# A change to a kernel

A Trainium2 kernel in Tile for eight cores. Each change is traced through the code before it is run; then its result is given, and at the end why.

## The reference

~~~python
import jax, jax.numpy as jnp
from jax import lax
import numpy as np
D_MODEL = 1024
BATCH = 1
SEQ = 512
DEPTH = 2
N_MIXERS = 2
RMS_EPS = 1e-6
GM_CHUNK = 128
GM_WIDTH = 2 * D_MODEL
GM_GROUPS = 8
GM_GROUP_DIM = GM_WIDTH // GM_GROUPS
RET_QK_DIM = 256
RET_HEADS = D_MODEL // RET_QK_DIM
RET_V_DIM = 2 * D_MODEL // RET_HEADS
RET_CHUNK = 128
ROPE_BASE = 10000.0
D_FF = 4 * D_MODEL
N_A = (DEPTH + 1) // 2
N_B = DEPTH // 2
kernel_name = "hybrid_gmlp_retention_trunk"
def rmsnorm(x, g):
    xf = x.astype(jnp.float32)
    y = xf * lax.rsqrt(jnp.mean(xf * xf, axis=-1, keepdims=True) + RMS_EPS)
    return (y * g.astype(jnp.float32)).astype(x.dtype)
def chunked_spatial_gating(xn, w_in, b_in, v_norm_g, w_s, b_s, w_out):
    B, S, _ = xn.shape
    nc = S // GM_CHUNK
    z = jax.nn.gelu(xn @ w_in + b_in)
    u, v = jnp.split(z, 2, axis=-1)
    v = rmsnorm(v, v_norm_g)
    v = v.reshape(B, nc, GM_CHUNK, GM_GROUPS, GM_GROUP_DIM)
    causal = jnp.tril(jnp.ones((GM_CHUNK, GM_CHUNK), dtype=bool))
    w = jnp.where(causal[None], w_s, 0.0)
    s = jnp.einsum('gts,bnsgc->bntgc', w, v) + b_s.T[:, :, None]
    s = s.reshape(B, S, GM_WIDTH)
    return (u * s) @ w_out
def rotary(t, cos, sin):
    t1, t2 = jnp.split(t, 2, axis=-1)
    return jnp.concatenate([t1 * cos - t2 * sin, t2 * cos + t1 * sin], axis=-1)
def retention(xn, w_in, head_norm_g, w_out):
    B, S, _ = xn.shape
    H, dk, dv, C = RET_HEADS, RET_QK_DIM, RET_V_DIM, RET_CHUNK
    nc = S // C
    f32 = jnp.float32
    proj = xn @ w_in
    q, k, v, g = jnp.split(proj, [H * dk, 2 * H * dk, 2 * H * dk + H * dv], axis=-1)
    q = q.reshape(B, S, H, dk).astype(f32)
    k = k.reshape(B, S, H, dk).astype(f32) * (dk ** -0.5)
    v = v.reshape(B, S, H, dv).astype(f32)
    pos = jnp.arange(S, dtype=f32)
    inv_freq = 1.0 / (ROPE_BASE ** jnp.linspace(0.0, 1.0, dk // 2, dtype=f32))
    ang = pos[:, None] * inv_freq[None, :]
    cos = jnp.cos(ang)[None, :, None, :]
    sin = jnp.sin(ang)[None, :, None, :]
    q = rotary(q, cos, sin)
    k = rotary(k, cos, sin)
    log_gamma = jnp.log(1.0 - 2.0 ** (-5.0 - jnp.arange(H, dtype=f32)))
    idx = jnp.arange(C, dtype=f32)
    diff = idx[:, None] - idx[None, :]
    inner_decay = jnp.where(diff >= 0, jnp.exp(log_gamma[:, None, None] * jnp.maximum(diff, 0.0)), 0.0)
    query_decay = jnp.exp(log_gamma[:, None] * (idx + 1.0))[None, :, :, None]
    key_decay = jnp.exp(log_gamma[:, None] * (C - 1.0 - idx))[None, :, :, None]
    chunk_decay = jnp.exp(log_gamma * C)[None, :, None, None]
    def to_chunks(t):
        return t.reshape(B, nc, C, H, t.shape[-1]).transpose(1, 0, 3, 2, 4)
    def step(state, qkv):
        qi, ki, vi = qkv
        scores = jnp.einsum('bhik,bhjk->bhij', qi, ki) * inner_decay
        o = jnp.einsum('bhij,bhjv->bhiv', scores, vi)
        o = o + jnp.einsum('bhik,bhkv->bhiv', qi * query_decay, state)
        state = state * chunk_decay + jnp.einsum('bhjk,bhjv->bhkv', ki * key_decay, vi)
        return state, o
    state0 = jnp.zeros((B, H, dk, dv), f32)
    _, o = lax.scan(step, state0, (to_chunks(q), to_chunks(k), to_chunks(v)))
    o = o.transpose(1, 0, 3, 2, 4).reshape(B, S, H, dv)
    o = rmsnorm(o, head_norm_g.reshape(H, dv)).reshape(B, S, H * dv)
    o = (o * jax.nn.silu(g.astype(f32))).astype(xn.dtype)
    return o @ w_out
def squared_relu_mlp(h, w1, w2):
    a = jax.nn.relu(h @ w1)
    return (a * a) @ w2
def setup_float32(seed: int = 0) -> dict:
    key = jax.random.key(0)
    ks = jax.random.split(key, 16)
    f32 = jnp.float32
    nrm = lambda k, shape, scale: jax.random.normal(k, shape, f32) * scale
    return {
        "x": nrm(ks[0], (BATCH, SEQ, D_MODEL), 1.0),
        "norm_mix_g": 1.0 + nrm(ks[1], (DEPTH, D_MODEL), 0.02),
        "norm_ffn_g": 1.0 + nrm(ks[2], (DEPTH, D_MODEL), 0.02),
        "a_w_in": nrm(ks[3], (N_A, D_MODEL, 2 * GM_WIDTH), D_MODEL ** -0.5),
        "a_b_in": nrm(ks[4], (N_A, 2 * GM_WIDTH), 0.02),
        "a_v_norm_g": 1.0 + nrm(ks[5], (N_A, GM_WIDTH), 0.02),
        "a_w_s": nrm(ks[6], (N_A, GM_GROUPS, GM_CHUNK, GM_CHUNK), GM_CHUNK ** -0.5),
        "a_b_s": 1.0 + nrm(ks[7], (N_A, GM_GROUPS, GM_CHUNK), 0.02),
        "a_w_out": nrm(ks[8], (N_A, GM_WIDTH, D_MODEL), GM_WIDTH ** -0.5),
        "b_w_in": nrm(ks[9], (N_B, D_MODEL, 2 * RET_HEADS * (RET_QK_DIM + RET_V_DIM)), D_MODEL ** -0.5),
        "b_head_norm_g": 1.0 + nrm(ks[10], (N_B, RET_HEADS * RET_V_DIM), 0.02),
        "b_w_out": nrm(ks[11], (N_B, RET_HEADS * RET_V_DIM, D_MODEL), (RET_HEADS * RET_V_DIM) ** -0.5),
        "mlp_w1": nrm(ks[12], (DEPTH, D_MODEL, D_FF), D_MODEL ** -0.5),
        "mlp_w2": nrm(ks[13], (DEPTH, D_FF, D_MODEL), D_FF ** -0.5),
        "final_norm_g": 1.0 + nrm(ks[14], (D_MODEL,), 0.02),
    }
def reference_float32(x, norm_mix_g, norm_ffn_g, a_w_in, a_b_in, a_v_norm_g, a_w_s, a_b_s, a_w_out,
              b_w_in, b_head_norm_g, b_w_out, mlp_w1, mlp_w2, final_norm_g):
    for i in range(DEPTH):
        h = rmsnorm(x, norm_mix_g[i])
        j = i // N_MIXERS
        if i % N_MIXERS == 0:
            h = chunked_spatial_gating(h, a_w_in[j], a_b_in[j], a_v_norm_g[j], a_w_s[j], a_b_s[j], a_w_out[j])
        else:
            h = retention(h, b_w_in[j], b_head_norm_g[j], b_w_out[j])
        x = x + h
        h = rmsnorm(x, norm_ffn_g[i])
        x = x + squared_relu_mlp(h, mlp_w1[i], mlp_w2[i])
    return rmsnorm(x, final_norm_g)
_drawn_inputs = setup_float32
def setup_float32(seed=0):
    import zlib
    import numpy as np
    out = dict(_drawn_inputs(seed))
    spreads = {}
    factors = {'a_b_in': 2.947,
     'a_v_norm_g': 16.573,
     'a_b_s': 18.127,
     'b_head_norm_g': 147.601,
     'final_norm_g': 23.462,
     'norm_ffn_g': 4.578}
    for name, (base, spread) in spreads.items():
        noise = np.random.default_rng([zlib.crc32(name.encode()), seed]).standard_normal(out[name].shape)
        drawn = base * np.exp(spread * noise) if base else spread * noise
        out[name] = __import__('jax').numpy.asarray(drawn.astype(out[name].dtype))
    for name, factor in factors.items():
        out[name] = (out[name] * factor).astype(out[name].dtype)
    return out
def setup_inputs():
    return {k: jnp.asarray(v).astype(jnp.bfloat16) for k, v in setup_float32(0).items()}
def reference(**inputs):
    out = reference_float32(**{k: v.astype(jnp.float32) for k, v in inputs.items()})
    return jax.tree.map(lambda v: v.astype(jnp.bfloat16), out)
~~~

## The kernel

This version passes the check below. Parts that the changes do not touch are left out, as marked.

~~~python
import numpy as np
import concourse.bass as bass
from concourse import mybir
from concourse import replica_groups as rg
G = [list(range(8))]
AF = mybir.ActivationFunctionType
ALU = mybir.AluOpType
AX = mybir.AxisListType
BF = mybir.dt.bfloat16
F32 = mybir.dt.float32
EPS = 1e-6
def input_shard_spec():
    c8 = ("core_a", "core_b", "hbm")
    return {
        "a_w_s": (None, c8, None, None),
        "a_b_s": (None, c8, None),
        "a_w_out": (None, c8, None),
        "b_w_out": (None, c8, None),
        "mlp_w1": (None, None, c8),
# ... lines 20 to 25 stand in the diff
    return np.asarray(a, np.float32).astype(ml_dtypes.bfloat16)
def _consts():
    f = np.float32
    inv = (1.0 / (f(10000.0) ** np.linspace(0.0, 1.0, 128, dtype=f))).astype(f)
    ang = np.arange(512, dtype=f)[:, None] * inv[None, :]
    cs = np.stack([np.cos(ang).T, np.sin(ang).T])
    lg = np.log(1.0 - 2.0 ** (-5.0 - np.arange(4, dtype=np.float64)))
    d = np.arange(512)[None, :] - np.arange(128)[:, None]
# ... lines 34 to 51 stand in the diff
    mm = nc.tensor.matmul
    V, S, P = nc.vector, nc.scalar, nc.gpsimd
    E = mybir.EngineType
    with tc.sbuf_pool(name="w", bufs=1) as wp, tc.sbuf_pool(name="act", bufs=1) as ap, \
            tc.sbuf_pool(name="rot", bufs=2) as rp, \
            tc.psum_pool(name="ps", bufs=6) as pp, tc.psum_pool(name="pss", bufs=2) as pq, \
            tc.manual_schedule(engines={E.PE, E.DVE, E.Activation, E.Pool, E.SP}):
        def ld(shape, src, name, dt=BF, eng=None, tag=None):
            t = wp.tile(shape, dt, name=name, tag=tag or name)
            (eng or nc.sync).dma_start(out=t[:], in_=src)
            return t
        def wld(src, name, tag=None):
            return ld([128, src.shape[0] // 128, src.shape[1]], src.rearrange("(k p) f -> p k f", p=128), name, tag=tag)
        x_d = ins["x"]
        aw = ins["a_w_in"][0]
        bw = ins["b_w_in"][0]
        xt = [None] * 4
        def ldx(c):
            xt[c] = ld([128, 1024], x_d[0, c * 128:(c + 1) * 128, :], f"xt{c}", tag=f"xt{c}")
# ... lines 71 to 79 stand in the diff
        mhalf = wp.tile([128, 4], F32, name="mhalf")
        V.memset(mhalf[:], -0.5)
        onesb = wp.tile([128, 128], BF, name="onesb")
        V.memset(onesb[:], 1.0)
        onesf = wp.tile([128, 128], F32, name="onesf")
        V.memset(onesf[:], 1.0)
        actw = wp.tile([128, 2], F32, name="actw")
        S.activation(actw[:], mhalf[:, 0:2], AF.Gelu_apprx_tanh)
        wv = wp.tile([128, 8, 256], BF, name="wv", tag="wv")
        for q in range(2):
            nc.sync.dma_start(out=wv[:, 4 * q:4 * q + 4, :], in_=aw[q * 512:(q + 1) * 512, bass.ds(pa + 2048, 256)].rearrange("(k p) f -> p k f", p=128))
        nc.sync.dma_start(out=grow[32:34, :], in_=ins["a_b_in"][0, bass.ds(pa, 256)].rearrange("(k p) -> k p", p=128))
        nc.sync.dma_start(out=grow[34:36, :], in_=ins["b_head_norm_g"][0].rearrange("(k p) -> k p", p=128))
        bvb = ld([128, 256], ins["a_b_in"][0, bass.ds(pa + 2048, 256)].partition_broadcast(128), "bvb")
        ldx(2)
        ldx(3)
        wu = wld(aw[:, bass.ds(pa, 256)], "wu", tag="wu")
        ws = ld([128, 128], ins["a_w_s"][0, 0], "ws")
        tri = ld([128, 128], tri_d[:, :], "tri")
        gvb = ld([128, 256], ins["a_v_norm_g"][0].partition_broadcast(128), "gvb")
        bs = ld([1, 128], ins["a_b_s"][0], "bs")
        xo = wp.tile([64, 1024], BF, name="xo")
        for h in range(2):
            nc.sync.dma_start(out=xo[h * 32:(h + 1) * 32, :], in_=x_d[0, bass.ds(ptk + h * 256, 32), :])
        pend = []
        def wpend(src, name, tag=None, parts=2):
            kn = src.shape[0] // 128
            t = wp.tile([128, kn, src.shape[1]], BF, name=name, tag=tag or name)
            r = src.rearrange("(k p) f -> p k f", p=128)
            st = kn // parts
            for q in range(parts):
# ... lines 111 to 113 left out
                pend.append(go)
            return t
        def load(n=1):
            for _ in range(n):
                if pend:
                    pend.pop(0)()
        wo = wld(ins["a_w_out"][0], "wo", tag="wo")
        w1, w2 = [None, None], [None, None]
        w1[0] = wpend(ins["mlp_w1"][0], "w1_0", parts=4)
        w2[0] = wpend(ins["mlp_w2"][0], "w2_0", parts=4)
        def mmps():
            return pp.tile([128, 512], F32, name="mmps")
        def smps():
            return pq.tile([128, 512], F32, name="smps")
        def bt(t):
            return t.unsqueeze(1).to_broadcast([128, 32, 8])
        def bb(t):
            return t.unsqueeze(2).to_broadcast([128, 32, 8])
        def two(t):
            return t.rearrange("p (b t) -> p b t", b=2)
        def buf_(shape, name, dt=BF):
            return ap.tile(shape, dt, name=name)
        gat = [[buf_([128, 256, 8], f"gat{i}{h}") for h in range(2)] for i in range(2)]
        gat.append(gat[0])
        rcv = [[buf_([128, 8, 256], f"rcv{i}{h}") for h in range(2)] for i in range(2)]
        rcv = rcv + rcv
        gvs = [buf_([128, 8, 2], f"gvs{h}", F32) for h in range(2)]
# ... lines 141 to 150 stand in the diff
                s = next(sems)
                inc = cc.remote_dma_broadcast_einops(dst, src, remote_sem=s, repeat="R p f -> S p R f")
                cc.wait_inc(s, inc, acquire=[dst])
            def alltoall(dst, src):
                s = next(sems)
                inc = cc.remote_dma_broadcast_einops(dst, src, remote_sem=s, rearrange="R p S f -> S p R f")
                cc.wait_inc(s, inc, acquire=[dst])
            def pairgather(dst, src):
                s = next(sems)
                for arm in tc.SwitchCoreId([E.Pool], n=128):
                    for x in range(2):
                        to = rg.get_cc_xor_peer_info(arm.logical, x)
                        cc.remote_dma(dst[:, arm.logical % 2, :, :], src, remote_sem=s, pid=to.peer_pid, routing_id=to.peer_routing_id, dma_engine_mask=to.peer_dma_mask)
                cc.wait_inc(s, 32, acquire=[dst])
            def gatherx(dst, x):
                allgather(dst[:].rearrange("p (r t) k -> p r (t k)", r=8), x[:].rearrange("p t k -> p (t k)"))
            for i in range(4):
# ... lines 168 to 174 stand in the diff
                    S.activation(junk[:], xt[c][:], AF.Square, accum_out=dst)
                else:
                    V.scalar_tensor_tensor(junk[:], xt[c][:], 1.0, xt[c][:], op0=ALU.mult, op1=ALU.mult, accum_out=dst)
            def rstat(ssq):
                rr = rp.tile([128, 2], F32, name="rr0")
                V.tensor_scalar(rr[:], ssq[:], 1.0 / 1024, EPS, op0=ALU.mult, op1=ALU.add)
                r0 = rp.tile([128, 2], F32, name="r0")
                P.tensor_tensor(r0[:], rr[:], mhalf[:, 0:2], op=ALU.pow)
                return r0
            def trans_mm(c):
                pt_ = pp.tile([128, 8, 128], BF, name="mmps")
                for k in range(8):
                    nc.tensor.transpose(pt_[:, k, :], xt[c][:, k * 128:(k + 1) * 128], eye[:])
                return pt_
            def trans_post(c, pt_, n):
                xT = xnT[c // 2][:, :, (c % 2) * 128:(c % 2) * 128 + 128]
                V.tensor_tensor(xT[:, 0:n, :], pt_[:, 0:n, :], gT[:, 0:n].unsqueeze(2).to_broadcast([128, n, 128]), op=ALU.mult)
                for k in range(n, 8):
                    S.activation(xT[:, k, :], pt_[:, k, :], AF.Copy, scale=gT[:, k:k + 1])
            def rowb(r0):
                dg = rp.tile([128, 2, 128], BF, name="dgo")
                for c in range(2):
# ... lines 197 to 203 stand in the diff
                psv = mmps()
                for c in range(2):
                    o = psv[:, c * 256:(c + 1) * 256]
                    for k in range(8):
                        mm(o, xnT[h][:, k, c * 128:(c + 1) * 128], wv[:, k, :], start=k == 0, stop=k == 7)
                return psv
            def V_pre(psv, r0):
                pre = rp.tile([128, 2, 256], F32, name="pre", tag="ropec")
                for c in range(2):
                    V.scalar_tensor_tensor(pre[:, c, :], psv[:, c * 256:(c + 1) * 256], r0[:, c:c + 1], bvb[:], op0=ALU.mult, op1=ALU.add)
                return pre
            def V_post(h, pre, dve):
                vs = rp.tile([128, 2, 256], BF, name="vs")
                vss = rp.tile([128, 2], F32, name="vss")
                junk = rp.tile([128, 1024], BF, name="junk")
                S.activation(vs[:], pre[:], AF.Gelu_apprx_tanh)
                S.activation(junk[:, :256], vs[:, 0, :], AF.Square, accum_out=vss[:, 0:1])
                if dve:
                    V.scalar_tensor_tensor(junk[:, 256:512], vs[:, 1, :], 1.0, vs[:, 1, :], op0=ALU.mult, op1=ALU.mult, accum_out=vss[:, 1:2])
                else:
                    S.activation(junk[:, 256:512], vs[:, 1, :], AF.Square, accum_out=vss[:, 1:2])
                allgather(gvs[h][:], vss[:])
                return vs
            def V_gain(vs):
                vgt = rp.tile([128, 2, 256], BF, name="vgt")
                V.tensor_tensor(vgt[:], vs[:], gvb[:].unsqueeze(1).to_broadcast([128, 2, 256]), op=ALU.mult)
                return vgt
            def U_mm(h, cb, hook=None):
                psu = mmps()
                for k in range(8):
                    if k == 4 and hook:
                        hook()
                    mm(psu[:, 0:256], wu[:, k, cb * 128:(cb + 1) * 128], xnT[h][:, k, :], start=k == 0, stop=k == 7)
                return psu
            def U_post(ut, psu, cb, rb):
                pre = rp.tile([128, 256], F32, name="upre")
                V.tensor_tensor(pre[:], psu[:, 0:256], rb[:], op=ALU.mult)
                S.activation(ut[:, cb, :], pre[:], AF.Gelu_apprx_tanh, bias=gT[:, 32 + cb:33 + cb])
# ... lines 242 to 244 left out
            def out_mm(w, kn, y, hooks={}):
                ps = [None] * 4
                PS[0] = ps
                ks = [[0, 1], [2, 3]] if kn == 4 else [[0, 1]]
                for pi, kk in enumerate(ks):
                    for q in range(4):
                        if pi == 0:
                            ps[q] = mmps()
                        for b in range(2):
                            d = 2 * q + b
                            for k in kk:
                                mm(ps[q][:, b * 256:(b + 1) * 256], w[:, k, d * 128:(d + 1) * 128], y[:, k, :], start=k == 0 and b == 0, stop=k == kn - 1, skip_group_check=True)
                        if (pi, q) in hooks:
                            hooks[(pi, q)]()
                return ps
            def out_post(h, ps, i, engs="AAVA"):
                src = rp.tile([128, 256, 8], BF, name="src", tag="src")
                for q in range(4):
                    dst, p_ = src[:, :, 2 * q:2 * q + 2].rearrange("p t b -> p b t"), two(ps[q][:])
                    if i == 2:
                        dst = src[:].rearrange("p (s k t) l -> p k s (t l)", s=8, k=8)[:, 2 * q:2 * q + 2]
                        p_ = ps[q][:].rearrange("p (b s t) -> p b s t", b=2, s=8)
                    if engs[q] == "A":
                        S.activation(dst, p_, AF.Copy)
                    elif engs[q] == "V":
                        V.tensor_copy(dst, p_)
                    else:
                        S.activation(dst[:, 0, :], ps[q][:, 0:256], AF.Copy)
                        V.tensor_copy(dst[:, 1, :], ps[q][:, 256:512])
                alltoall(rcv[i][h][:], src[:].rearrange("p (s t) k -> p s (t k)", s=8))
            def sum8(i, h, on_pe):
                r = rcv[i][h]
                if on_pe:
                    pz = smps()
# ... lines 279 to 281 left out
                a = rp.tile([128, 4, 256], BF, name="sa")
# ... lines 283 to 288 left out
            def sq_of(x):
                sq = rp.tile([128, 32, 8], BF, name="sq")
                S.activation(sq[:], x[:], AF.Square)
                return sq
            def rinv2(sq):
                pz = smps()
                for k in range(8):
                    mm(pz[:, 0:32], onesb[:], sq[:, :, k], start=k == 0, stop=k == 7)
                a = rp.tile([128, 32], F32, name="ra")
                V.tensor_scalar(a[:], pz[:, 0:32], 1.0 / 1024, EPS, op0=ALU.mult, op1=ALU.add)
                b = rp.tile([128, 32], F32, name="rb")
                V.reciprocal(b[:], a[:])
                return b
            def rinv_a(sq):
                pz = smps()
# ... lines 304 to 312 left out
            def rinv_b(dg):
                pr = smps()
                mm(pr[:, 0:32], onesf[0:32, :], dg[:], start=True, stop=True)
                return pr[:, 0:32]
            xown = [ap.tile([128, 32, 8], F32, name=f"xown{h}") for h in range(2)]
            def own():
                po = pp.tile([128, 8, 64], BF, name="mmps")
                for k in range(8):
                    nc.tensor.transpose(po[:, k, :], xo[:, k * 128:(k + 1) * 128], eye[0:64, 0:64])
# ... lines 322 to 324 left out
            def prep_ws():
                pw = pp.tile([128, 128], BF, name="mmps")
                nc.tensor.transpose(pw[:], ws[:], eye[:])
                V.tensor_tensor(wT[:], pw[:], tri[:], op=ALU.mult)
            def RV_a(h):
                t1 = rp.tile([128, 2], F32, name="t1")
                V.tensor_reduce(t1[:], gvs[h][:].rearrange("p r c -> p c r"), axis=AX.X, op=ALU.add)
                t2 = rp.tile([128, 2], F32, name="t2")
                V.tensor_scalar(t2[:], t1[:], 1.0 / 2048, EPS, op0=ALU.mult, op1=ALU.add)
# ... lines 334 to 336 left out
            def RV_b(rv):
                wts = rp.tile([128, 2, 128], BF, name="wts")
                for c in range(2):
                    V.tensor_scalar(wts[:, c, :], wT[:], rv[:, c:c + 1], None, op0=ALU.mult)
                return wts
            def SP_mm(wts, vgt):
                pss = mmps()
                mm(pss[:], onesb[0:1, :], bs[:].unsqueeze(1).to_broadcast([1, 4, 128]), start=True, stop=False, skip_group_check=True)
                for cb in range(2):
                    for c in range(2):
                        o = pss[:, cb * 256 + c * 128: cb * 256 + (c + 1) * 128]
                        mm(o, vgt[:, c, cb * 128:(cb + 1) * 128], wts[:, c, :], start=False, stop=True, skip_group_check=True)
                return pss
            def SP_post(pss, ut):
                y = rp.tile([128, 2, 256], BF, name="y")
                V.tensor_tensor(y[:], two(pss[:]), ut[:], op=ALU.mult)
                return y
            def send_g(h, x, g0, gi):
                xg = rp.tile([128, 32, 8], BF, name="xg")
                V.tensor_tensor(xg[:], x[:], bt(gT[:, g0:g0 + 8]), op=ALU.mult)
                gatherx(gat[gi][h], xg)
            def res0(i, h, x, name, on_pe):
                z = sum8(i, h, on_pe)
                t = ap.tile([128, 32, 8], F32, name=f"{name}{h}")
                V.tensor_tensor(t[:], z, x[:], op=ALU.add)
                return t
            def mlp_res(i, h, x, rr, on_pe=False):
                z = sum8(i, h, on_pe)
                t0 = rp.tile([128, 32, 8], F32, name="t0")
                V.tensor_tensor(t0[:], z, bb(rr[:]), op=ALU.mult)
                t = ap.tile([128, 32, 8], F32, name=f"xr{i}{h}")
                V.tensor_tensor(t[:], t0[:], x[:], op=ALU.add)
                return t
            def MI(h, l, gi, hooks={}, keep=0):
                h2 = rp.tile([128, 4, 256], BF, name="h2")
                for f in range(4):
                    psh = mmps()
                    if f == 0:
                        for _ in range(keep):
                            mm(psh[:], warm[:, 0:128], warm[:], start=True, stop=True)
                    for k in range(8):
                        mm(psh[:, 0:256], w1[l][:, k, f * 128:(f + 1) * 128], gat[gi][h][:, :, k], start=k == 0, stop=k == 7)
                    hr = rp.tile([128, 256], F32, name="hr")
                    S.activation(hr[:], psh[:, 0:256], AF.Relu)
                    V.tensor_tensor(h2[:, f, :], hr[:], hr[:], op=ALU.mult)
                    if f in hooks:
# ... lines 383 to 389 stand in the diff
                x2[h] = mlp_res(1, h, x1[h], r2[h], on_pe)
                send_g(h, x2[h], 8, 1)
                sqs[h] = sq_of(x2[h])
            def ret_rows(h, dg):
                pr = rinv_b(dg)
                rs = rp.tile([128, 32], F32, name="rs")
                V.tensor_copy(rs[:], pr)
                allgather(grb[h][:], rs[:])
            def ret_tabs(h):
                rb = grb[h][:].rearrange("p r t -> p (r t)")
                c_ = rp.tile([128, 2, 256], F32, name="csr")
                V.tensor_tensor(c_[:], cs[:, :, h * 256:(h + 1) * 256], rb.unsqueeze(1).to_broadcast([128, 2, 256]), op=ALU.mult)
                csr[h] = c_
            def ret_cols(h):
                rb = grb[h][:].rearrange("p r t -> p (r t)")
                pz = smps()
                for c in range(2):
                    mm(pz[:, c:c + 1], rb[0:1, c * 128:(c + 1) * 128], onesf[0:1, 0:1], start=True, stop=True)
                t = rp.tile([128, 2], F32, name="rcl")
                S.activation(t[:], pz[:, 0:2], AF.Copy)
                return t
            def projT(h, w, hook=None):
                gt = gat[1][h]
                ps = mmps()
                for b in range(2):
                    for k in range(8):
                        mm(ps[:, b * 256:(b + 1) * 256], w[:, k, b * 128:(b + 1) * 128], gt[:, :, k], start=k == 0, stop=k == 7)
                    if b == 0 and hook:
                        hook()
                return ps
            def rope_a(h, ps):
                m1 = rp.tile([128, 2, 256], F32, name="ropec")
                m2 = rp.tile([128, 2, 256], F32, name="ropes")
                cT = csr[h][:, 0, :].unsqueeze(1).to_broadcast([128, 2, 256])
                sT = csr[h][:, 1, :].unsqueeze(1).to_broadcast([128, 2, 256])
                V.tensor_tensor(m1[:], two(ps[:]), cT, op=ALU.mult)
                V.tensor_tensor(m2[:], two(ps[:]), sT, op=ALU.mult)
                return m1, m2
            def rope_b(h, m):
# ... lines 429 to 431 left out
                V.tensor_tensor(r[:, 1, :], m1[:, 1, :], m2[:, 0, :], op=ALU.add)
                pairgather(qk[h][:], r[:])
            def rope(h, ps):
                rope_b(h, rope_a(h, ps))
            def EV_mm(h, hook=None):
                gt = gat[1][h]
                psv = mmps()
                for c in range(2):
                    for k in range(8):
                        mm(psv[:, c * 256:(c + 1) * 256], gt[:, c * 128:(c + 1) * 128, k], wbv[:, k, :], start=k == 0, stop=k == 7)
# ... lines 442 to 445 left out
                for c in range(2):
                    S.activation(v_[:, c, :], psv[:, c * 256:(c + 1) * 256], AF.Copy, scale=rc[:, c:c + 1])
# ... lines 448 to 450 left out
            def EG_scale(h, psg):
                rb = grb[h][:].rearrange("p r t -> p (r t)")
                g_ = rp.tile([128, 2, 256], F32, name="gsc", tag="ropes")
                V.tensor_tensor(g_[:], two(psg[:]), rb.unsqueeze(1).to_broadcast([128, 2, 256]), op=ALU.mult)
                return g_
            def EG_silu(h, g_):
                s_ = rp.tile([128, 2, 256], BF, name="sg")
                S.activation(s_[:], g_[:], AF.Silu)
                sg[h] = s_
            def SC(h):
                sTs = []
                for jb in range(2 * h + 2):
# ... lines 463 to 465 left out
                    ps = mmps()
                    for kb in range(2):
                        mm(ps[:, :n], qk[jb // 2][:, 1, kb, (jb % 2) * 128:(jb % 2) * 128 + 128], qk[h][:, 0, kb, i0:256], start=kb == 0, stop=kb == 1)
                    st = rp.tile([128, 256], BF, name=f"st{jb}")
                    V.tensor_tensor(st[:, :n], ps[:, :n], dec[:, dd:dd + n], op=ALU.mult)
                    sTs.append((st, i0, n))
                return sTs
            def O_mm(h, sTs):
                po_ = mmps()
                for db in range(2):
                    for jb, (st, i0, n) in enumerate(sTs):
                        mm(po_[:, db * 256 + i0: db * 256 + 256], vr[jb // 2][:, jb % 2, db * 128:(db + 1) * 128], st[:, :n], start=jb == 0, stop=jb == 2 * h + 1)
                osq = rp.tile([128, 2, 256], BF, name="osq")
                S.activation(osq[:], two(po_[:]), AF.Square)
                return po_, osq
            def O_y(h, po_):
                y = rp.tile([128, 2, 256], BF, name="y")
                for db in range(2):
                    V.scalar_tensor_tensor(y[:, db, :], po_[:, db * 256:(db + 1) * 256], gT[:, 34 + db:35 + db], sg[h][:, db, :], op0=ALU.mult, op1=ALU.mult)
                return y
            def O_ss(h, osq):
                pz = smps()
                for db in range(2):
                    mm(pz[:, 0:256], onesb[:], osq[:, db, :], start=db == 0, stop=db == 1)
                oss = rp.tile([128, 8, 32], F32, name="oss")
                S.activation(oss[:], pz[:, 0:256].rearrange("p (s t) -> p s t", s=8), AF.Copy)
                alltoall(gro[h][:], oss[:])
            def RO_a(h):
                pz = smps()
                for q in range(8):
                    mm(pz[0:32, q // 2:q // 2 + 1], gro[h][0:1, q, :], onesf[0:1, 0:1], start=q % 2 == 0, stop=q % 2 == 1)
                a = rp.tile([32, 4], F32, name="m2")
                V.tensor_scalar(a[:], pz[0:32, 0:4], 1.0 / 512, EPS, op0=ALU.mult, op1=ALU.add)
# ... lines 499 to 501 left out
                V.tensor_tensor(dg[:], eye[0:32, 0:32].unsqueeze(1).to_broadcast([32, 4, 32]), b[:].unsqueeze(2).to_broadcast([32, 4, 32]), op=ALU.mult)
                return dg
            def RO_b(dg):
                pr = smps()
                mm(pr[:, 0:128], onesf[0:32, :], dg[:].rearrange("p d t -> p (d t)"), start=True, stop=True)
                rob = rp.tile([128, 4, 32], BF, name="robh")
                S.activation(rob[:], pr[:, 0:128].rearrange("p (d t) -> p d t", d=4), AF.Copy)
                return rob
            def ro_scale(h, rob):
                sc = rp.tile([128, 2, 4, 8, 32], BF, name="sc", tag="src")
                r = rcv[2][h][:].rearrange("p (d w) (k t) -> p w d k t", w=2, k=8)
                for w in range(2):
                    V.tensor_tensor(sc[:, w], r[:, w], rob[:].unsqueeze(2).to_broadcast([128, 4, 8, 32]), op=ALU.mult)
                return sc
            def res3_mm(sc, pz, qs):
                for q in qs:
                    mm(pz[:, 0:256], eye[:], sc[:, q // 4, q % 4].rearrange("p k t -> p (k t)"), start=q == 0, stop=q == 7)
# ... lines 519 to 527 stand in the diff
                rob = rp.tile([128, 256], F32, name="rob")
                S.activation(rob[:], pr[:, 0:256], AF.Copy)
                return rob
            sq_a = rp.tile([128, 2], F32, name="ssq0")
            sq_b = rp.tile([128, 2], F32, name="ssq0")
            ssq0(0, True, sq_a[:, 0:1])
            ssq0(1, True, sq_a[:, 1:2])
            pt0 = trans_mm(0)
            gvecs(0, 16)
            trans_post(0, pt0, 5)
            pt1 = trans_mm(1)
            trans_post(1, pt1, 8)
            r_a = rstat(sq_a)
            pv0 = V_mm(0)
            dg_a = rowb(r_a)
            ssq0(2, True, sq_b[:, 0:1])
            pre0 = V_pre(pv0, r_a)
            vs0 = V_post(0, pre0, False)
# ... lines 546 to 552 stand in the diff
            ssq0(3, True, sq_b[:, 1:2])
            u0 = newut()
            pu00 = U_mm(0, 0)
            U_post(u0, pu00, 0, rb_a)
            pu01 = U_mm(0, 1)
            vg0 = V_gain(vs0)
            r_b = rstat(sq_b)
            rv0 = RV_a(0)
# ... lines 561 to 594 left out
            S.activation(actw[:], mhalf[:, 0:2], AF.Silu)
            hd = nc.sync.snap((pid // 2) * 256 + (pid % 2) * 1024)
            wqk = wpend(bw[:, bass.ds(hd, 256)], "wqk", tag="wv")
            wbv = wpend(bw[:, bass.ds(pa + 2048, 256)], "wbv")
            wbg = wpend(bw[:, bass.ds(pa + 4096, 256)], "wbg")
            sq = {}
            def m0a():
                r2[0] = rinv2(sq10)
            def m0b():
                x1[1] = res0(0, 1, xown[1], "x1", False)
                send_g(1, x1[1], 16, 0)
                sq[1] = sq_of(x1[1])
                load(2)
            h20 = MI(0, 0, 0, hooks={0: m0a, 2: m0b})
            cs = ld([128, 2, 512], cs_d[:, :, :].rearrange("a p t -> p a t"), "cs")
            dec = ld([128, 512], dec_d[bass.ds(pid, 1), :, :].rearrange("o p n -> p (o n)"), "dec")
            def m0c():
                r2[1] = rinv2(sq[1])
            po = out_mm(w2[0], 4, h20)
            out_post(0, po, 1)
            load(2)
            h21 = MI(1, 0, 0, hooks={0: m0c, 3: lambda: x2sum(0, True)})
            load(4)
            def m1a():
                sq["d"] = rinv_a(sqs[0])
            def m1b():
                ret_rows(0, sq["d"])
            po = out_mm(w2[0], 4, h21, hooks={(0, 3): m1a, (1, 2): m1b})
            out_post(1, po, 1)
            load(8)
            wbo = wpend(ins["b_w_out"][0], "wbo", tag="wo")
            w1[1] = wpend(ins["mlp_w1"][1], "w1_1", parts=4)
            w2[1] = wpend(ins["mlp_w2"][1], "w2_1", parts=4)
# ... lines 628 to 658 left out
            EG_post(1, psg1)
            pz3 = smps()
            res3_mm(sc0, pz3, range(4))
            oo1, osq1 = O_mm(1, sT1)
            res3_mm(sc0, pz3, range(4, 8))
            res3(0, pz3)
            yy1 = O_y(1, oo1)
            O_ss(1, osq1)
# ... lines 667 to 673 stand in the diff
                m2a()
                m2b()
            def m2c():
                st["sc"] = ro_scale(1, RO_b(st["ro"]))
            def m2d():
                pz = smps()
# ... lines 680 to 793 stand in the diff
~~~

## The check

Each version is built for the chip and then run in the instruction-level simulator with its race detector on. The run must end, and the outputs must be finite and agree with the reference within bounds. A version can fail by a data race, a semaphore race, a deadlock, NaN or inf, wrong values, a read of memory that it has not written, or a refusal by the build. The simulator fills memory that was never written with NaN and refuses most reads of bytes that still belong to an earlier tile. Tile gives a tile its slot at its first write; tiles of one tag take their slots in the order in which the code first writes them, while other ready work may be reordered; a deadlock over slots is found when the kernel is built. The race detector takes semaphore waits and drains, with what follows from them, as order. Queue order serves between TensorE's matmuls and transposes, except in the row-tile case below; on another engine it does not order a compute instruction's write after an earlier compute instruction's read, whatever the distance. It also counts as data races, when nothing orders them, two engines on one PSUM bank and 32-partition quadrant, reads included; two matmuls from different row tiles of one tiling mode into one bank and quadrant; and two Pool instructions in which different Q7 cores both read or both write the same 16 partitions, the cores being counted from each operand's start partition. A wait on an engine's compute instruction covers its earlier compute instructions. Most reads of SBUF or PSUM bytes last written under another tensor's name are refused, padding included.

## Change 1, to the kernel above

~~~diff
--- before.py
+++ after.py
@@ -20,6 +20,7 @@
         "mlp_w2": (None, c8, None),
         "a_v_norm_g": (None, c8),
         "b_head_norm_g": (None, c8),
+        "final_norm_g": (c8,),
     }
 def _bf(a):
     import ml_dtypes
@@ -34,18 +35,15 @@
     dec = np.stack([np.where(d >= 0, np.exp(l * np.maximum(d, 0)), 0.0) / 16.0 for l in lg])
     dec8 = np.repeat(dec, 2, axis=0)
     tri = (np.arange(128)[None, :] >= np.arange(128)[:, None])
-    p = np.arange(128)
-    gm = ((p[None, :, None] // 16 == np.arange(8)[:, None, None]) & (p[None, :, None] % 16 == np.arange(16)[None, None, :])).astype(np.float32)
-    return _bf(cs), _bf(dec8), _bf(np.eye(128)), _bf(tri), gm
+    return _bf(cs), _bf(dec8), _bf(np.eye(128)), _bf(tri)
 def kernel(tc, ins, outs):
     nc = tc.nc
     out = outs[0]
-    cs_n, dec_n, eye_n, tri_n, gm_n = _consts()
+    cs_n, dec_n, eye_n, tri_n = _consts()
     cs_d = nc.inline_tensor(cs_n, "c_rope")
     dec_d = nc.inline_tensor(dec_n, "c_decay")
     eye_d = nc.inline_tensor(eye_n, "c_eye")
     tri_d = nc.inline_tensor(tri_n, "c_tri")
-    gm_d = nc.inline_tensor(gm_n, "c_gm")
     pid = nc.sync.partition_id()
     pa = pid * 256
     ptk = pid * 32
@@ -71,9 +69,8 @@
         ldx(0)
         ldx(1)
         eye = ld([128, 128], eye_d[:, :], "eye", eng=nc.scalar)
-        grow = wp.tile([44, 128], BF, name="grow")
+        grow = wp.tile([36, 128], BF, name="grow")
         nc.scalar.dma_start(out=grow[0:16, :], in_=ins["norm_mix_g"].rearrange("l (k p) -> (l k) p", p=128))
-        nc.scalar.dma_start(out=grow[36:44, :], in_=ins["final_norm_g"].rearrange("(k p) -> k p", p=128))
         nc.scalar.dma_start(out=grow[16:32, :], in_=ins["norm_ffn_g"].rearrange("l (k p) -> (l k) p", p=128))
         warm = wp.tile([128, 512], BF, name="warm")
         V.memset(warm[:], 1.0)
@@ -141,10 +138,11 @@
         gro = [buf_([128, 8, 32], f"gro{h}", F32) for h in range(2)]
         grb = [buf_([128, 8, 32], f"grb{h}", F32) for h in range(2)]
         qk = [buf_([128, 2, 2, 256], f"qk{h}") for h in range(2)]
-        gfs = [buf_([128, 8, 1], f"gfs{i}", F32) for i in range(4)]
+        gr3 = [buf_([128, 8, 32], f"gr3{h}", F32) for h in range(2)]
+        gx3 = [buf_([128, 8, 32], f"gx3{h}") for h in range(2)]
         rcf = [[rcv[1][h][:].rearrange("p s f -> p (s f)")[:, i * 1024:(i + 1) * 1024].rearrange("p (s f) -> p s f", s=8) for i in range(2)] for h in range(2)]
-        gfn = [[gat[1][h][:].rearrange("p t k -> p (t k)")[:, i * 1024:(i + 1) * 1024] for i in range(2)] for h in range(2)]
-        shared = [t[:] for l in (*gat[:2], *rcv[:2], gvs, gro, gfs, grb, qk) for t in l]
+        gfn = [[gat[1 - h][i][:].rearrange("p t k -> p (t k)")[:, 0:1032].rearrange("p (r f) -> p r f", r=8) for i in range(2)] for h in range(2)]
+        shared = [t[:] for l in (*gat[:2], *rcv[:2], gvs, gro, gr3, gx3, grb, qk) for t in l]
         with tc.collective(replica_groups=G, shared_outs=shared, sems=32) as cc:
             sems = iter(cc.sems)
             def allgather(dst, src):
@@ -168,7 +166,7 @@
                 wps = mmps()
                 mm(wps[:], warm[:, 0:128], warm[:], start=True, stop=True)
             xnT = [ap.tile([128, 8, 256], BF, name=f"xnT{h}", tag=f"xnT{h}") for h in range(2)]
-            gT = wp.tile([128, 44], F32, name="gT")
+            gT = wp.tile([128, 36], F32, name="gT")
             def ssq0(c, on_act, dst):
                 junk = rp.tile([128, 1024], BF, name="junk")
                 if on_act:
@@ -197,7 +195,7 @@
                     V.tensor_scalar(dg[:, c, :], eye[:], r0[:, c:c + 1], None, op0=ALU.mult)
                 return dg
             def gvecs(lo, hi):
-                pg = pq.tile([128, 44], BF, name="smps")
+                pg = pq.tile([128, 36], BF, name="smps")
                 nc.tensor.transpose(pg[:, 0:hi - lo], grow[lo:hi, :], eye[lo:hi, lo:hi])
                 V.tensor_copy(gT[:, lo:hi], pg[:, 0:hi - lo])
             def V_mm(h):
@@ -383,7 +381,7 @@
                         hooks[f]()
                 return h2
             x1, r2, x2 = [None] * 2, [None] * 2, [None] * 2
-            x3, r3 = [None] * 2, [None] * 2
+            r3 = [None] * 2
             csr, sqs = [None] * 2, [None] * 2
             vr, sg = [None] * 2, [None] * 2
             def x2sum(h, on_pe):
@@ -519,9 +517,21 @@
             def res3(h, pz):
                 t = ap.tile([128, 32, 8], F32, name=f"x3{h}")
                 V.tensor_tensor(t[:], pz[:, 0:256].rearrange("p (k t) -> p t k", k=8), x2[h][:], op=ALU.add)
-                x3[h] = t
                 send_g(h, t, 24, 2)
                 sq["3", h] = sq_of(t)
+                xa = rp.tile([128, 8, 32], BF, name="xa3")
+                V.tensor_copy(xa[:], t[:].rearrange("p t k -> p k t"))
+                alltoall(gx3[h][:], xa[:])
+            def r3_send(h):
+                allgather(gr3[h][:], rinv2(sq["3", h])[:])
+            def r3_cols(h):
+                rb = gr3[h][:].rearrange("p r t -> p (r t)")
+                pz = smps()
+                for c in range(2):
+                    mm(pz[:, c:c + 1], rb[0:1, c * 128:(c + 1) * 128], onesf[0:1, 0:1], start=True, stop=True)
+                t = rp.tile([128, 2], F32, name="r3c")
+                S.activation(t[:], pz[:, 0:2], AF.Copy)
+                r3[h] = t
             def ROB(dg):
                 pr = smps()
                 mm(pr[:, 0:256], onesb[:], dg[:].rearrange("p c t -> p (c t)"), start=True, stop=True)
@@ -546,7 +556,7 @@
             load(4)
             pt2 = trans_mm(2)
             pt3 = trans_mm(3)
-            gvecs(0, 44)
+            gvecs(0, 36)
             trans_post(2, pt2, 8)
             trans_post(3, pt3, 8)
             rb_a = ROB(dg_a)
@@ -667,7 +677,7 @@
             po1 = out_mm(wbo, 2, yy1)
             out_post(1, po1, 2, engs="AAAA")
             def m2a():
-                r3[0] = rinv2(sq["3", 0])
+                r3_send(0)
             def m2b():
                 st["ro"] = RO_a(1)
             def m2ab():
@@ -680,114 +690,77 @@
                 res3_mm(st["sc"], pz, range(8))
                 res3(1, pz)
             h20 = MI(0, 1, 2, hooks={0: m2ab, 2: m2c})
-            gm = ld([128, 16], gm_d[bass.ds(pid, 1), :, :].rearrange("o p n -> p (o n)"), "gm", dt=F32)
-            fin = [dict(), dict()]
+            gfb = ld([128, 128], ins["final_norm_g"][:].partition_broadcast(128), "gfb")
+            fin = {}
             def f_mm(w, h2, i, hooks={}):
-                y = h2[:].rearrange("p k (s t) -> p k s t", s=8)[:, :, :, 16 * i:16 * i + 16]
-                n = 4 if i == 0 else 2
-                ps = [mmps() for _ in range(8 // n)]
-                order = [(d, k) for k in range(4) for d in range(8)] if i == 0 else [(d, k) for d in range(8) for k in range(4)]
-                for j, (d, k) in enumerate(order):
-                    mm(ps[d // n][:, (d % n) * 128:(d % n) * 128 + 128], w[:, k, d * 128:(d + 1) * 128], y[:, k], start=k == 0 and (d % n == 0 or i == 1), stop=k == 3, skip_group_check=True)
+                n = 512 if i == 0 else 256
+                nb = 1024 // n
+                ps = [mmps() for _ in range(nb)]
+                order = [(b, k) for k in range(4) for b in range(nb)] if i == 0 else [(b, k) for b in range(nb) for k in range(4)]
+                for j, (b, k) in enumerate(order):
+                    mm(ps[b][:, 0:n], h2[:, k, i * 128:(i + 1) * 128], w[:, k, b * n:(b + 1) * n], start=k == 0, stop=k == 3)
                     if j in hooks:
                         hooks[j]()
                 return ps
             def f_send(h, i, ps):
-                src = rp.tile([128, 128, 8], BF, name="srcf", tag="sa")
-                n = 8 // len(ps)
+                src = rp.tile([128, 1024], BF, name="srcf", tag="sa")
+                n = 1024 // len(ps)
                 for q, p_ in enumerate(ps):
-                    dst = src[:, :, n * q:n * q + n].rearrange("p t b -> p b t")
-                    p_ = p_[:, 0:n * 128].rearrange("p (b t) -> p b t", b=n)
                     if q % 2 == 1:
-                        S.activation(dst, p_, AF.Copy)
+                        S.activation(src[:, q * n:(q + 1) * n], p_[:, 0:n], AF.Copy, scale=r3[h][:, i:i + 1])
                     else:
-                        V.tensor_copy(dst, p_)
-                alltoall(rcf[h][i], src[:].rearrange("p (s t) k -> p s (t k)", s=8))
+                        V.tensor_scalar(src[:, q * n:(q + 1) * n], p_[:, 0:n], r3[h][:, i:i + 1], None, op0=ALU.mult)
+                alltoall(rcf[h][i], src[:].rearrange("p (s f) -> p s f", s=8))
             def f_sum(h, i):
                 pz = mmps()
+                mm(pz[:, 0:128], gx3[h][:, 4 * i:4 * i + 4, :].rearrange("p r t -> p (r t)"), eye[:], start=True, stop=False)
                 for q in range(8):
-                    mm(pz[:, 0:128], eye[:], rcf[h][i][:, q, :], start=q == 0, stop=q == 7)
-                z = pz[:, 0:128].rearrange("p (t k) -> p t k", k=8)
-                ts = slice(16 * i, 16 * i + 16)
-                t0 = rp.tile([128, 16, 8], F32, name="ft0")
-                V.tensor_tensor(t0[:], z, r3[h][:, ts].unsqueeze(2).to_broadcast([128, 16, 8]), op=ALU.mult)
-                x4 = rp.tile([128, 16, 8], F32, name="fx4")
-                V.tensor_tensor(x4[:], t0[:], x3[h][:, ts, :], op=ALU.add)
-                xg = rp.tile([128, 16, 8], BF, name="fxg")
-                V.tensor_tensor(xg[:], x4[:], gT[:, 36:44].unsqueeze(1).to_broadcast([128, 16, 8]), op=ALU.mult)
-                s_ = rp.tile([128, 16, 8], BF, name="fsq")
-                S.activation(s_[:], x4[:], AF.Square)
-                fin[h, i] = dict(sq=s_)
-                allgather(gfn[h][i].rearrange("p (r f) -> p r f", r=8), xg[:].rearrange("p t k -> p (t k)"))
-            def f_ssq(h, i):
-                pz = smps()
-                mm(pz[:, 0:128], onesb[:], fin[h, i]["sq"][:].rearrange("p t k -> p (t k)"), start=True, stop=True)
-                oss = rp.tile([128, 1], F32, name="fss")
-                junk = rp.tile([128, 16, 8], BF, name="fjk")
-                V.scalar_tensor_tensor(junk[:], pz[:, 0:128].rearrange("p (t k) -> p t k", k=8), 1.0, gm[:].unsqueeze(2).to_broadcast([128, 16, 8]), op0=ALU.mult, op1=ALU.mult, accum_out=oss[:])
-                allgather(gfs[2 * h + i][:], oss[:])
-            def f_out_mm(h, i):
-                g = gfn[h][i].rearrange("p (t k) -> p t k", k=8)
-                pts = []
-                for b in range(2):
-                    pt_ = pp.tile([128, 4, 128], BF, name="mmps")
-                    for k in range(4):
-                        nc.tensor.transpose(pt_[:, k, :], g[:, :, 4 * b + k], eye[:])
-                    pts.append(pt_)
-                fin[h, i]["pt"] = pts
+                    mm(pz[:, 0:128], eye[:], rcf[h][i][:, q, :], start=False, stop=q == 7)
+                xg = rp.tile([128, 129], BF, name="fxg")
+                junk = rp.tile([128, 128], BF, name="fjk")
+                V.tensor_tensor(xg[:, 0:128], pz[:, 0:128], gfb[:], op=ALU.mult)
+                with nc.allow_low_precision(reason="one rounding of the finished sum"):
+                    S.activation(junk[:], pz[:, 0:128], AF.Square, accum_out=xg[:, 128:129])
+                allgather(gfn[h][i], xg[:])
             def f_rows(h, i):
                 t1 = rp.tile([128, 1], F32, name="ft1")
-                V.tensor_reduce(t1[:], gfs[2 * h + i][:].rearrange("p r o -> p o r"), axis=AX.X, op=ALU.add)
+                V.tensor_reduce(t1[:], gfn[h][i][:, :, 128:129].rearrange("p r o -> p o r"), axis=AX.X, op=ALU.add)
                 t2 = rp.tile([128, 1], F32, name="ft2")
                 V.tensor_scalar(t2[:], t1[:], 1.0 / 1024, EPS, op0=ALU.mult, op1=ALU.add)
                 rf = rp.tile([128, 1], F32, name="rf")
                 P.tensor_tensor(rf[:], t2[:], mhalf[:, 0:1], op=ALU.pow)
-                fin[h, i]["r"] = rf
+                fin[h, i] = rf
             def f_out(h, i):
-                rf = fin[h, i]["r"]
-                fo = rp.tile([128, 1024], BF, name="fo", tag="junk")
-                o = out[0, h * 256:(h + 1) * 256, :].rearrange("(r j) c -> r j c", r=8)
-                for b in range(2):
-                    sl = slice(b * 512, (b + 1) * 512)
-                    p_ = fin[h, i]["pt"][b][:].rearrange("p k d -> p (k d)")
-                    if b == 1:
-                        S.activation(fo[:, sl], p_, AF.Copy, scale=rf[:, 0:1])
-                    else:
-                        V.tensor_scalar(fo[:, sl], p_, rf[:, 0:1], None, op0=ALU.mult)
-                    nc.sync.dma_start(out=o[:, 16 * i:16 * i + 16, sl], in_=fo[:, sl])
-            fin = {}
-            pa0 = f_mm(w2[1], h20, 0, hooks={15: m2d})
+                rf = fin[h, i]
+                fo = rp.tile([128, 8, 128], BF, name="fo", tag="junk")
+                g = gfn[h][i]
+                V.tensor_scalar(fo[:, 0:4, :], g[:, 0:4, 0:128], rf[:, 0:1], None, op0=ALU.mult)
+                S.activation(fo[:, 4:8, :], g[:, 4:8, 0:128], AF.Copy, scale=rf[:, 0:1])
+                for b, eng in ((0, nc.sync), (1, nc.scalar if h == 1 else nc.sync)):
+                    eng.dma_start(out=out[0, h * 256 + i * 128: h * 256 + (i + 1) * 128, b * 512:(b + 1) * 512], in_=fo[:, 4 * b:4 * b + 4, :].rearrange("p r f -> p (r f)"))
+            r3_cols(0)
+            pa0 = f_mm(w2[1], h20, 0, hooks={3: m2d})
             f_send(0, 0, pa0)
             pb0 = f_mm(w2[1], h20, 1)
             f_send(0, 1, pb0)
-            sq31 = sq["3", 1]
             def fa0():
-                r3[1] = rinv2(sq31)
+                r3_send(1)
                 f_sum(0, 0)
-            def fa2():
-                f_ssq(0, 0)
-                f_sum(0, 1)
-            h21 = MI(1, 1, 2, hooks={1: fa0, 3: fa2})
+            h21 = MI(1, 1, 2, hooks={1: fa0, 3: lambda: f_sum(0, 1)})
             def fb0():
-                f_ssq(0, 1)
-                f_out_mm(0, 0)
+                r3_cols(1)
                 f_rows(0, 0)
                 f_out(0, 0)
             def fb1():
-                f_out_mm(0, 1)
                 f_rows(0, 1)
                 f_out(0, 1)
-            pa1 = f_mm(w2[1], h21, 0, hooks={19: fb0})
+            pa1 = f_mm(w2[1], h21, 0, hooks={3: fb0})
             f_send(1, 0, pa1)
-            pb1 = f_mm(w2[1], h21, 1, hooks={15: fb1})
+            pb1 = f_mm(w2[1], h21, 1, hooks={7: fb1})
             f_send(1, 1, pb1)
             f_sum(1, 0)
-            f_ssq(1, 0)
             f_sum(1, 1)
-            f_ssq(1, 1)
-            f_out_mm(1, 0)
             f_rows(1, 0)
             f_out(1, 0)
-            f_out_mm(1, 1)
             f_rows(1, 1)
             f_out(1, 1)
~~~

### Trace

1. Hunks in order.
 - `final_norm_g` becomes sharded by `c8`, so the local shape is 128.
 - `_consts` drops `gm`.
 - `grow` shrinks from 44 to 36 rows and loses its final-norm load.
 - `gfs` goes; `gr3` (F32) and `gx3` (BF16) arrive, both [128,8,32] and both in `shared`.
 - `gfn[h][i]` now views `gat[1 - h][i]`, elements 0:1032, as [128,8,129].
 - `gT` and `pg` go from 44 to 36 columns, and `gvecs(0, 36)` follows.
 - The `x3` list goes. `res3` adds `xa3` and an alltoall into `gx3`; `r3_send` and `r3_cols` are new.
 - `m2a` calls `r3_send(0)`.
 - The tail is rewritten token-major: `f_mm`, `f_send`, `f_sum`, `f_rows`, `f_out` and their hooks.

2. Constants and gains. `grow` rows 0:16, 16:32, 32:34 and 34:36 each have a load, so 36 rows are written. The surviving columns used are 0:8, 8:16, 16:24, 24:32, 32+cb and 34+db, at most 35. The final gain now comes from `gfb`, `partition_broadcast(128)` of 128 local values, the form `gvb` uses. Nothing printed still reads `gT[:, 36:44]`, `gm` or `gfs`.

3. Semaphore count, since `sems=32` feeds `next(sems)`. Users outside the tail: `V_post` 2, `send_g` 6 (x1, x2, x3), `out_post` 6, `ret_rows` 2, `pairgather` 2, `O_ss` 2, giving 20. The old tail had `f_send` 4, `f_sum` 4, `f_ssq` 4, so 32. The new tail has `f_send` 4, `f_sum` 4, `gx3` 2, `gr3` 2, again 32. Each collective keeps its own semaphore, so no wait can be met by a different increment.

4. Is the layout right? `h2` is [ff 128, 4, 256 tokens]. `f_mm` for i=0: b in 0..1, n=512, `h2[:, k, 0:128]` stationary, `w[:, k, b*512:...]` moving, so the output is [128 tokens, 512 dims], one full bank. First trip (b0,k0) starts bank 0, second (b1,k0) starts bank 1, last (b1,k3) stops. Each start clears only its own bank. For i=1, n=256 in four tiles, 16 matmuls. Hook indices 3, 3 and 7 lie within 8, 8 and 16.

5. Scale. `rinv2` gives 1/(mean+eps), the square needed after squared relu, on all partitions for 32 owned tokens. `gr3[h][p, r, t]` is token 32r+t. `r3_cols` turns `rb[0:1, c*128:(c+1)*128]` into a column with a 1x1 one: column c is tokens 128c to 128c+127. `f_send` uses column i for token block i. They agree.

6. Residual and sum. `xa` is [p, k, t]; the alltoall splits k over cores, so core k holds `gx3[p, R, t]`, dim 128k+p of token 32R+t. In `f_sum`, R from 4i to 4i+3 gives 128 tokens; with `eye` as moving operand the matmul yields [tokens, dims]. `rcf[h][i][:, q, :]` is core q's partial for the same dims, and eight identity matmuls add it with start=False. `gfb` holds those same dims, as the shard order matches `pa = pid * 256` beside sharded `a_v_norm_g`. Does rounding the residual to bf16 hurt? One rounding near 0.4 percent; the output is bf16 too, so this is small.

7. Sum of squares. `accum_out=xg[:, 128:129]` is BF16 and sits under `allow_low_precision`. ScalarE adds fp32 results in its accumulator (the Trainium skill's page on ScalarE activation tables), so only the finished sum is rounded. `f_rows` adds eight of them into F32 and divides by 1024. `f_out` stores r*128+f as column, rows h*256+i*128+p. Output coverage is complete, and the halves b=0 and b=1 are disjoint. Whether the builder takes a BF16 `accum_out` under that guard is not printed.

8. Reuse of `gat`. Does a peer write `gat` while it is still read? `gfn[0][0]` and `gfn[0][1]` are `gat[1][0]` and `gat[1][1]`, read by `projT`, `EV_mm` and the gate matmul on PE. The write leaves in `f_sum(0, i)`, after PE waited for all eight increments on `rcf[0][i]`. A peer's part leaves only after V and S evacuated its `pa0` or `pb0`, later on PE than every retention matmul; matmuls complete in program order (the Trainium skill, TensorE). Closed.
 `gfn[1][0]` and `gfn[1][1]` are `gat[0][0]` and `gat[0][1]`, which are `gat[2]`, read by `MI(0,1,2)` and `MI(1,1,2)`. Their writes follow `rcf[1][i]` from all peers, made from `h21`, thus after both MI calls. Closed likewise. The old mapping would have needed no such argument for gat[0]; the new one holds it anyway.

9. First readers of new bytes. `gfn` reads cover 8×129=1032 elements, all written by the allgather under the name `gat`. `gx3` and `gr3` are written once per half before their acquiring readers. `xg` is filled by V (0:128) and S (128) before the send. `sq["3", 1]` is set in `m2d` inside `pa0`, before `fa0`.

10. Deadlock over engines and slots. `pa0` holds 2 `mmps` slots, `pb0` wants 4, total 6 = `bufs=6`; older MI slots free through Relu on S. `f_send(0, 0)` needs `r3[0]`, whose S copy is issued earlier, in `r3_cols(0)`, fed by `r3_send(0)` in MI hook 0. `fb0` runs `r3_cols(1)` after `r3_send(1)` in `fa0`, and takes an `smps` slot and no `mmps` slot. The Pool `pow` in `f_rows(0, 0)` waits for gathers that every core issues earlier, in MI(1). No cycle.

11. Banks. In `f_sum` V (multiply by `gfb`) and S (Square) both read `pz`, one bank. Could they collide? Both are accesses of one tile, and the framework serialises two engines on a bank within a tensor; `trans_post(0, pt0, 5)` depends on the same. In `f_send` each bank has a single reader. No Pool op gains a PSUM operand, and every PSUM write by PE is F32.

12. Space. Gone: `ft0`, `fx4`, `fsq`, the old `fxg`, `gfs`. Added: about 3 KiB of `gr3` and `gx3` plus `xa3`. Growth is under 2 KiB and a total cannot be formed.

13. Weighing. Every suspicion about values, semaphores, ordering and slots closes on printed lines. The riskiest access is the peer write of 1032 elements into `gat[0][1]`; the line that closes it is `cc.wait_inc(s, inc, acquire=[dst])` for `rcf[1][1]`, met only after each peer finished `MI(1, 1, 2)`. What is left is the BF16 accumulator output and 258-byte rows, which nothing printed forbids. A pass is forecast.

Verdict before the run: it passes the check (chance of passing: 83 in 100).

### Result

The version passed the check.

## Why change 1 passed

A near version produced NaN or inf:

~~~text
concourse.bass_interp.WorkerFailure: Worker process crashed during simulation: 1 (exit code 1), 2 (exit code 1), 3 (exit code 1), 4 (exit code 1)
Worker 1 raised bass_rust.NonfiniteError: fxg_1901 has 1 nan elements, 0.006009615384615385%
(The other workers' errors are in this exception's `raised`, and on stderr.)
~~~

From that version to this one:

~~~diff
--- before.py
+++ after.py
@@ -142,5 +142,5 @@
         gx3 = [buf_([128, 8, 32], f"gx3{h}") for h in range(2)]
         rcf = [[rcv[1][h][:].rearrange("p s f -> p (s f)")[:, i * 1024:(i + 1) * 1024].rearrange("p (s f) -> p s f", s=8) for i in range(2)] for h in range(2)]
-        gfn = [[gat[1 - h][i][:].rearrange("p t k -> p (t k)")[:, 0:1040].rearrange("p (r f) -> p r f", r=8) for i in range(2)] for h in range(2)]
+        gfn = [[gat[1 - h][i][:].rearrange("p t k -> p (t k)")[:, 0:1032].rearrange("p (r f) -> p r f", r=8) for i in range(2)] for h in range(2)]
         shared = [t[:] for l in (*gat[:2], *rcv[:2], gvs, gro, gr3, gx3, grb, qk) for t in l]
         with tc.collective(replica_groups=G, shared_outs=shared, sems=32) as cc:
@@ -717,12 +717,13 @@
                 for q in range(8):
                     mm(pz[:, 0:128], eye[:], rcf[h][i][:, q, :], start=False, stop=q == 7)
-                xg = rp.tile([128, 130], BF, name="fxg")
+                xg = rp.tile([128, 129], BF, name="fxg")
                 junk = rp.tile([128, 128], BF, name="fjk")
                 V.tensor_tensor(xg[:, 0:128], pz[:, 0:128], gfb[:], op=ALU.mult)
-                S.activation(junk[:], pz[:, 0:128], AF.Square, accum_out=xg[:, 128:130].bitcast(F32))
+                with nc.allow_low_precision(reason="one rounding of the finished sum"):
+                    S.activation(junk[:], pz[:, 0:128], AF.Square, accum_out=xg[:, 128:129])
                 allgather(gfn[h][i], xg[:])
             def f_rows(h, i):
                 t1 = rp.tile([128, 1], F32, name="ft1")
-                V.tensor_reduce(t1[:], gfn[h][i][:, :, 128:130].bitcast(F32).rearrange("p r o -> p o r"), axis=AX.X, op=ALU.add)
+                V.tensor_reduce(t1[:], gfn[h][i][:, :, 128:129].rearrange("p r o -> p o r"), axis=AX.X, op=ALU.add)
                 t2 = rp.tile([128, 1], F32, name="ft2")
                 V.tensor_scalar(t2[:], t1[:], 1.0 / 1024, EPS, op0=ALU.mult, op1=ALU.add)
~~~

The easiest place to break was the row statistic that travels with the gathered data. `f_sum` puts the sum of squares into the last column of `xg`, and the check rejects any NaN element that `allgather(gfn[h][i], xg[:])` reads from it as bf16.

Here the line is `S.activation(junk[:], pz[:, 0:128], AF.Square, accum_out=xg[:, 128:129])`, inside `nc.allow_low_precision`. The finished sum is rounded once to bf16, so each element of `xg` is a real, finite number, and `f_rows` reads it as bf16 into an F32 sum.

The near version made `xg` 130 wide and wrote an F32 through `xg[:, 128:130].bitcast(F32)`. The low 16 bits of an F32 are arbitrary mantissa bits; read as bf16 they are NaN when the eight exponent bits are all ones and the fraction is not zero. The message says `fxg_1901 has 1 nan elements, 0.006009615384615385%`, and 128 × 130 = 16640 elements, 1/16640 being that percentage. The message does not name the column, but columns 0:128 come from the same line in the version that passed, and the upper half of a finite F32 cannot read as NaN, so the NaN is the low half. So the raw bits were finite as F32 and were flagged only because `allgather(gfn[h][i], xg[:])` reads them through a bf16 view, with no bitcast.

The other risk, reuse of `gat` by peers, is held by `cc.wait_inc(s, inc, acquire=[dst])` on `rcf` together with PE program order.

On a chip. No chip run of this version is shown, and a pass in the simulator leaves that open.

The trace in hindsight. The forecast was right. Step 7 met the deciding line and found the sum real and rounded once, but did not name what an F32 view in a bf16 tile would do. Its doubt, "Whether the builder takes a BF16 `accum_out` under that guard is not printed", is settled by the pass, as is the 258-byte row. Recounts hold: 20 + 12 = 32 semaphores, 8×129=1032, 2 + 4 slots of 6. Step 8's reuse argument holds, though its "all eight increments" are eight senders, each of which adds more than one to the count. Step 11's rule on banks is right, and "In `f_send` each bank has a single reader" is true. False: step 11's "every PSUM write by PE is F32", since `gvecs` and `trans_mm` transpose into BF tiles in PSUM; nothing turned on it. Step 10's older slots rested partly on left-out lines.

To carry over. When a change packs an F32 value into a bf16 tile by bitcast, check the view of every read of those bytes, sends included, since the simulator tests most operands, this send's source among them, in the dtype of the view they are read through and the low half can read as NaN in bf16; storing the value in the tile's own type avoids it if one rounding is acceptable.
